# A change to a kernel

A Trainium2 kernel in raw Bass. Each change is traced through the code before it is run; then its result is given, and at the end why.

## The inputs

From the reference program:

~~~python
D_MODEL = 1024
BATCH = 1
SEQ = 4096
DEPTH = 1
DEC_BATCH = 1
DEC_SEQ = 32
PAST_LEN = 4096
CHUNK = 64
D_MIX = D_MODEL
D_A = D_MIX // 2
D_B = D_MIX - D_A
CONV_A = 3
CONV_B = 31
RMS_EPS = 1e-6
LN_EPS = 1e-5
D_IN = 4 * D_A + 3 * D_B
SPLITS = [D_A, 2 * D_A, 3 * D_A, 4 * D_A, 4 * D_A + D_B, 4 * D_A + 2 * D_B]
kernel_name = "hybrid_shortconv_conformerconv_stream_step"
_drawn_inputs = setup_inputs
def setup_inputs(seed: int = 0) -> dict:
    key = jax.random.key(seed)
    ks = jax.random.split(key, 14)
    f32 = jnp.float32
    return {
        "x_prompt": jax.random.normal(ks[0], (BATCH, SEQ, D_MODEL), f32),
        "x_sample": jax.random.normal(ks[1], (DEC_BATCH, DEC_SEQ, D_MODEL), f32),
        "state_conv_a": jax.random.normal(ks[2], (DEPTH, DEC_BATCH, CONV_A - 1, D_A), f32),
        "state_conv_b": 0.5 * jax.random.normal(ks[3], (DEPTH, DEC_BATCH, CONV_B - 1, D_B), f32),
        "norm_g": 1.0 + 0.02 * jax.random.normal(ks[4], (DEPTH, D_MODEL), f32),
        "w_in": jax.random.normal(ks[5], (DEPTH, D_MODEL, D_IN), f32) * D_MODEL ** -0.5,
        "conv_a_w": jax.random.normal(ks[6], (DEPTH, CONV_A, D_A), f32) * CONV_A ** -0.5,
        "conv_b_w": jax.random.normal(ks[7], (DEPTH, CONV_B, D_B), f32) * CONV_B ** -0.5,
        "conv_b_bias": 0.02 * jax.random.normal(ks[8], (DEPTH, D_B), f32),
        "ln_b_g": 1.0 + 0.02 * jax.random.normal(ks[9], (DEPTH, D_B), f32),
        "ln_b_b": 0.02 * jax.random.normal(ks[10], (DEPTH, D_B), f32),
        "w_out": jax.random.normal(ks[11], (DEPTH, D_MIX, D_MODEL), f32) * D_MIX ** -0.5,
        "final_norm_g": 1.0 + 0.02 * jax.random.normal(ks[12], (D_MODEL,), f32),
    }
def setup_inputs(seed=0):
    import zlib
    import numpy as np
    out = dict(_drawn_inputs(seed))
    spreads = {}
    factors = {'conv_b_bias': 6.37, 'ln_b_g': 8.0, 'ln_b_b': 8.0, 'final_norm_g': 2.888}
    for name, (base, spread) in spreads.items():
        noise = np.random.default_rng([zlib.crc32(name.encode()), seed]).standard_normal(out[name].shape)
        drawn = base * np.exp(spread * noise) if base else spread * noise
        out[name] = __import__('jax').numpy.asarray(drawn.astype(out[name].dtype))
    for name, factor in factors.items():
        out[name] = (out[name] * factor).astype(out[name].dtype)
    return out
~~~

## The kernel

This version passes the check below. Parts that the changes do not touch are left out, as marked.

~~~python
import concourse.bass as bass
from concourse import mybir
from contextlib import ExitStack
F32 = mybir.dt.float32
F32R = mybir.dt.float32r
I32 = mybir.dt.int32
ALU = mybir.AluOpType
ACT = mybir.ActivationFunctionType
P = 128
D = 1024
KC = D // P
DA = 512
JT = DA // P
SEQ, SAMPLE = 4096, 32
# ... lines 15 to 19 left out
TB = 460
# ... lines 21 to 24 left out
STAT_ROWS = TB // STAT_COLS
HALF = KC // 2
# ... lines 27 to 32 left out
UNITS = 5
PERIODS = UNITS * G14
# ... lines 35 to 53 left out
P1, P5, P6, P2, P7, P3, P4 = range(7)
# ... lines 55 to 113 left out
def tap_plan():
    todo = [(job, k) for job in range(JOBS) for k in range(KB)]
    before, after, end = {}, {}, {}
    for n in range(PERIODS):
        quota = tap_quota(n)
        before[n], after[n] = [], []
        for part, limit in ((before[n], min(4, quota)), (after[n], quota)):
            while todo and len(before[n]) + len(after[n]) < limit:
                job, k = todo[0]
                made = period_of("ga", job // JT, job % JT) + 1
# ... lines 124 to 132 left out
OB = 512
RT = OB // P
OBLOCKS = SEQ // OB
PAIRS = SEQ // (2 * P)
ACC_BANK, STAT_BANK, SQUARE_BANK = 6, 7, 6
# ... lines 138 to 141 left out
RAW_E, RAW_F, STAGE = 1, 2, 3
OUT_FORMS = [P1, P2, P3, P5, P7, P6, P4]
# ... lines 144 to 148 left out
def form_step(n):
    e, j = divmod(n - II - 1, FORM_PERIODS)
    return (e, j) if 0 <= e < JT and j < len(OUT_FORMS) else None
def form_done(e, j):
    return len(OUT_FORMS) * e + j + 1
def build_program(nc, A):
    ctx = ExitStack()
    with ctx:
        def sb(name, shape, dt=F32, scope=ctx):
            return scope.enter_context(nc.sbuf_tensor(name, shape, dt))
# ... lines 159 to 162 left out
        def sem(name):
            return ctx.enter_context(nc.semaphore(name))
# ... lines 165 to 182 left out
        minus_half = sb("minus_half", [P, 1])
        eps = sb("rms_eps", [P, 1])
# ... lines 185 to 191 left out
        ssq = sb("half_row_mean_sq", [P, 4])
        mean_sq = sb("row_mean_sq_eps", [P, 4])
        rstd = sb("rstd", [P, 2])
# ... lines 195 to 201 left out
        spread = sb("rstd_spread", [P, TB + 4], F32, early)
# ... lines 203 to 215 left out
        oa = sb("out_a", [P, JT, OB])
# ... lines 217 to 230 left out
        ps = ctx.enter_context(nc.psum_tensor("ps", [P, 8, 512], F32))
# ... lines 232 to 355 left out
        ln = sem("ln_steps")
# ... lines 357 to 359 left out
        ln_cols_sum = sem("ln_columns_summed")
        ln_cols_var = sem("ln_columns_var")
        ln_cols_rstd = sem("ln_columns_rstd")
# ... lines 363 to 369 stand in the diff
        h_sq = sem("h_halves_squared")
        h_part = sem("h_mean_square_parts")
        h_rstd = sem("h_rstd")
# ... lines 373 to 389 left out
        def wait_tile(eng, n, t):
# ... lines 391 to 394 left out
            else:
                eng.wait_ge(product_done, product(n, P4))
        def wait_evacuated(eng, n, t):
            if kind(n) == "zz" or t in (0, 2):
                eng.wait_ge(act_made, ACT_AT[n, TILE_QUARTER[t]])
            else:
                eng.wait_ge(dve_made, DVE_AT[n, F2[kind(n)] + ("1" if t == 1 else "2")])
# ... lines 402 to 471 left out
        def ln_event(L, step):
            at = {"centre": 1, "squares": 3, "normalised": 4}
            if L == 0:
                return at.get(step, 6)
            return 6 + 5 * (L - 1) + at.get(step, 5)
# ... lines 477 to 480 left out
        def wait_out_a(eng, m):
            if m == 0:
                eng.wait_ge(oa_first_in, 16)
            else:
                eng.wait_ge(oa_in, 16 * (m // 2 + 1))
        def out_a(m):
            if m == 0:
                return oa_first[:, :, 0:P], oa_first[:, :, P:2 * P]
            at = 2 * P * (m % 2)
            return oa[:, :, at:at + P], oa[:, :, at + P:at + 2 * P]
        def out_b(m):
            at = 2 * P * (m % 2)
            rows = cb[m // 2 % 2]
            return rows[:, :, at:at + P], rows[:, :, at + P:at + 2 * P]
        def form_at(m, i):
            return 7 * m + i
        def form_part(m, i, part, f32=False):
            place = (FORMS_F32 if f32 else FORMS)[form_at(m, i) % FORM_PLACES]
            return place[:, part, :].rearrange("p (e t) -> p e t", e=JT)
        def wait_form_free(eng, m, i):
            f = form_at(m, i)
            if f >= FORM_PLACES:
                eng.wait_ge(out_done, f - FORM_PLACES + 1)
            elif f < 5:
                eng.wait_ge(half_done, 52 + f)
# ... lines 506 to 538 stand in the diff
            chan = lambda t: t.rearrange("(j p) k -> p j k", p=P)
            consts = [(wb[:, :, :], chan(A["conv_b_w"])), (wa[:, :, :], chan(A["conv_a_w"])),
# ... lines 541 to 567 left out
            def spread_rstd(w, b):
# ... lines 569 to 573 left out
                sp.dma_start(spread[:, 0:TB], rstd_d[:, at:at + TB].to_broadcast([P, TB])).then_inc(x_spread, 16)
# ... lines 575 to 651 left out
            def spill(n):
# ... lines 653 to 655 left out
                def stored(first):
                    part = sets[:, s, first:first + blocks, :].rearrange("p b t -> p (b t)")
# ... lines 658 to 694 left out
            def first_loads(g, c):
# ... lines 696 to 701 left out
                if g == 11 and c in (0, 2):
                    if c == 0:
# ... lines 704 to 706 left out
                        sp.wait_ge(ln, ln_event(0, "squares"))
# ... lines 708 to 719 left out
            def load_x_rows(m):
                if m >= 2:
                    sp.wait_ge(y_out[m % 2], 32 * (m // 2))
                if m == PAIRS:
# ... lines 724 to 727 left out
            def store_y(m, t):
                sp.wait_ge(y_done, 2 * m + t + 1)
# ... lines 730 to 737 stand in the diff
                sp.wait_ge(ln, ln_event(L - 1, "gated"))
                w = ln_width(L)
# ... lines 740 to 747 stand in the diff
            for r in range(4):
                src = A["xT"][0, :, r // 2].rearrange("p (k t) -> p k t", t=TB)
# ... lines 750 to 766 left out
            sp.dma_start(spread[:, 0:TB], rstd_d[:, at:at + TB].to_broadcast([P, TB])).then_inc(first_rstd_in, 16)
# ... lines 768 to 821 left out
            for s in range(2):
                sp.wait_ge(spill_ab[s], ab_sent(PERIODS - 2 + s))
                sp.wait_ge(spill_dc[s], dc_sent(PERIODS - 2 + s))
# ... lines 825 to 830 left out
            sp.dma_start(fgain[:, :], A["final_norm_g"].to_broadcast([P, D])).then_inc(fg_in, 16)
            for m in range(PAIRS):
                L = m // 2
                for i in range(7):
# ... lines 835 to 845 left out
                    if t == 12 and L + 2 <= OBLOCKS:
                        load_zb(L + 2)
            for t in range(2):
                store_y(PAIRS - 1, t)
# ... lines 850 to 852 left out
            for s in range(2):
                sp.wait_ge(y_out[s], 16 * PAIRS)
        @block.gpsimd
        def _(pool):
            pool.memset(ones[:, :], 1.0).then_inc(ready0, 1)
            pool.memset(eps[:, :], RMS_EPS).then_inc(ready0, 1)
            pool.memset(ln_eps[:, :], LN_EPS).then_inc(ready0, 1)
            pool.memset(minus_half[:, :], -0.5).then_inc(ready0, 1)
            pool.memset(mean_w_f32[:, :], 1.0 / DA).then_inc(ready0, 1)
            pool.memset(ident[:, :], 0.0).then_inc(ready0, 1)
# ... lines 863 to 877 stand in the diff
                pool.tensor_tensor(mean_sq[rows, 0:1], ssq[rows, 0:1], eps[rows, :], ALU.add).then_inc(last_ms, 1)
                pool.wait_ge(last_ms, 1)
                pool.wait_ge(last_sq, 2)
                pool.tensor_tensor(mean_sq[rows, 2:3], ssq[rows, 1:2], mean_sq[rows, 0:1], ALU.add).then_inc(last_ms, 1)
                pool.wait_ge(last_ms, 2)
                pool.tensor_tensor(rstd[rows, 0:1], mean_sq[rows, 2:3], minus_half[rows, :], ALU.pow).then_inc(last_rstd, 1)
            def x_row_rstd(b, count):
# ... lines 885 to 889 left out
                pool.tensor_tensor(x_rs[0:STAT_ROWS, cols], x_var[0:STAT_ROWS, cols],
                                   minus_half[0:STAT_ROWS, :].to_broadcast([STAT_ROWS, STAT_COLS]),
                                   ALU.pow).then_inc(x_rstd, 1)
            def x_mean_square(w, b):
                cols = slice(STAT_COLS * b, STAT_COLS * (b + 1))
                pool.wait_ge(row_sq, 8 * (w - 1) + STAT_COLS * (b + 1))
                pool.tensor_tensor(x_var[0:STAT_ROWS, cols], x_sq_sum[0:STAT_ROWS, cols],
                                   eps[0:STAT_ROWS, :].to_broadcast([STAT_ROWS, STAT_COLS]), ALU.add).then_inc(x_ms, 1)
            def x_scale(w, e):
                pool.wait_ge(x_gain, 16 * (w - 1) + e + 1)
                pool.wait_ge(x_spread, 16 * stat_count(w, e // KC))
                part = st[:, e // HALF, e % HALF, :]
                pool.tensor_tensor(part, part, spread[:, 0:TB], ALU.mult).then_inc(x_scaled, 1)
# ... lines 903 to 914 left out
            def weight_sums(g):
# ... lines 916 to 922 left out
                pool.tensor_tensor(low(4), w21, w22, ALU.add).then_inc(w_sum, 1)
# ... lines 924 to 990 left out
            def last_quarter(n):
# ... lines 992 to 994 left out
                pool.tensor_tensor(sets[:, s, QC, :], sets[:, s, QC, :], sets[:, s, QD, :],
                                   ALU.add).then_inc(c22_made, 1)
            def sums(L):
                w, s = ln_width(L), L % 2
                pool.wait_ge(cb_in[s], cb_arrived(L))
                if L == 0:
                    pool.wait_ge(wr_out, 16 * FORM_STEPS)
                else:
                    pool.wait_ge(ln, ln_event(L - 1, "gated" if L == 1 else "squares"))
                pool.tensor_tensor(ta[:, :, 0:w], cb[s][:, 0:2, 0:w], cb[s][:, 2:4, 0:w],
                                   ALU.add).then_inc(ln_sum, 1)
                pool.wait_ge(ln_sum, 2 * L + 1)
                pool.tensor_tensor(ta[:, 0, 0:w], ta[:, 0, 0:w], ta[:, 1, 0:w], ALU.add).then_inc(ln_sum, 1)
            def sum_low(L):
                w = ln_width(L)
                pool.wait_ge(ln_sum_hi, L + 1)
                pool.tensor_tensor(ta_split[:, 0, 0:w], ta[:, 0, 0:w], ta_split[:, 1, 0:w].bitcast(F32),
                                   ALU.subtract).then_inc(ln_sum_lo, 1)
            def column_rstd(L):
                c = col_tiles(L)
                pool.wait_ge(ln_cols_var, L + 1)
                pool.tensor_tensor(rstd_cols[:, 0:c], var_cols[:, 0:c], minus_half[:, :].to_broadcast([P, c]),
                                   ALU.pow).then_inc(ln_cols_rstd, 1)
            def out_form_step(e, j):
# ... lines 1019 to 1021 left out
                made = ring_f32[:, STAGE, 1, :]
                of = {P1: b11, P2: b21, P3: b22, P5: made, P7: b12, P6: b11, P4: b21}[OUT_FORMS[j]]
                if j < 3:
                    pool.wait_ge(wr_in, 32 * (e + 1))
                else:
# ... lines 1027 to 1031 left out
                    x, y, op = {3: (b12, b11, ALU.subtract), 4: (b22, b12, ALU.subtract), 5: (b12, b11, ALU.add),
                                6: (b21, b11, ALU.subtract)}[j]
                    pool.tensor_tensor(of, x, y, op).then_inc(wr_sum, 1)
                    pool.wait_ge(wr_sum, JT * e + j - 2)
# ... lines 1036 to 1048 stand in the diff
                pool.tensor_tensor(sample_rows[:, part, 0:SAMPLE], (cb[0] if x else oa)[:, :, 0:SAMPLE],
                                   sample_rows[:, part, SAMPLE:2 * SAMPLE].bitcast(F32), ALU.subtract).then_inc(sample_lo, 1)
            x_row_rstd(0, 1)
            pool.wait_ge(first_row_sq, STAT_COLS)
            pool.tensor_tensor(x_var[0:STAT_ROWS, STAT_COLS:2 * STAT_COLS], x_sq_sum[0:STAT_ROWS, STAT_COLS:2 * STAT_COLS],
                               eps[0:STAT_ROWS, :].to_broadcast([STAT_ROWS, STAT_COLS]), ALU.add).then_inc(x_ms, 1)
# ... lines 1055 to 1079 left out
            for n in range(III, PERIODS):
# ... lines 1081 to 1086 left out
                if g == 5:
                    sum_low(0)
                for part in range(3):
                    for r in late_split(n, part):
                        late_low(r)
                    if part == 0 and g == 10:
                        column_rstd(0)
                if g == 4:
                    sums(0)
                if g == 13:
                    form_low(0, P1)
# ... lines 1098 to 1133 stand in the diff
            def first_square(r):
                act.wait_ge(first_x_in[r], 16)
                act.activation(first_squares[:, 2 * r:2 * r + 2, :], st[:, r // 2, 2 * (r % 2):2 * (r % 2) + 2, :],
                               ACT.Square, scale=RMS_SCALE).then_inc(first_sq, 1)
            def first_mean_square():
                act.wait_ge(first_stat, 1)
                act.activation(x_var[0:STAT_ROWS, 0:STAT_COLS], first_stats, ACT.Identity,
                               bias=eps[0:STAT_ROWS, :]).then_inc(x_ms, 1)
            def first_row_square(c):
                act.wait_ge(first_rows_in[c], 16)
                part = first_rows[0:STAT_ROWS, c, :]
                act.activation(part, part, ACT.Square, scale=RMS_SCALE,
# ... lines 1146 to 1151 left out
            def times_gain(w, e):
# ... lines 1153 to 1155 left out
                part = st[:, x, e % HALF, :]
                act.activation(part, part, ACT.Copy, scale=gain[:, k:k + 1]).then_inc(x_gain, 1)
# ... lines 1158 to 1166 left out
            def weight_high(g, p):
                if p < 2:
                    wait_chunks_free(act, g)
                    act.wait_ge(w_in[p][g % 2], 16 * (g // 2 + 1))
                    of = raw_weights(g, p)
                else:
                    act.wait_ge(w_sum, 4 * g + 2 * p - 2)
                    of = chunks(g, 2 * p, 2 * p + 2, True)[:, :, 1, :]
                act.activation(chunks(g, 2 * p, 2 * p + 2)[:, :, 0, :], of, ACT.Copy).then_inc(
# ... lines 1176 to 1186 left out
            def form_high(w, i):
# ... lines 1188 to 1192 left out
                for h in range(2):
                    k = slice(2 * h, 2 * h + 2)
                    of = xf_f32[:, i, HALF + 2 * h:HALF + 2 * h + 2, :] if src[2] is None else st[:, src[2], k, :]
                    act.activation(xf[:, i, k, :], of, ACT.Copy).then_inc(xf_hi, 1)
            def x8_high(r):
                act.wait_ge(x_scaled, 48 + 4 * (r // 2) + 4)
                act.wait_ge(product_done, product(III - 1, P1))
# ... lines 1200 to 1210 left out
            def copy(n, i, quarter, copied):
                bank = set_banks(n)[0 if i == P5 else 2]
                act.wait_ge(product_done, product(n, i))
                act.activation(sets[:, n % 2, quarter, :], ps[:, bank, 0:TB], ACT.Copy).then_inc(copied, 1)
            def gate_in_place(n):
# ... lines 1216 to 1218 left out
                for x, name in enumerate(act_ops(n)):
# ... lines 1220 to 1223 left out
                    else:
                        act.wait_ge(c22_made, n - II + 1)
                        src = ps[:, set_banks(n)[2], 0:TB] if name == "D" else q
                        if name == "D":
                            act.wait_ge(product_done, product(n, P4))
                        act.activation(q, src, FUNC[kind(n)]).then_inc(act_made, 1)
            def out_form_high(e, j):
                f = form_done(e, j) - 1
                need(act, wr_out, 16 * f)
                if j < 3:
                    act.wait_ge(wr_in, 32 * (e + 1))
                else:
                    act.wait_ge(wr_sum, JT * e + j - 2)
                of = {P1: ring_f32[:, RAW_E, 0, :], P2: ring_f32[:, RAW_F, 0, :], P3: ring_f32[:, RAW_F, 1, :],
                      P5: ring_f32[:, STAGE, 1, :], P7: ring_f32[:, RAW_E, 1, :], P6: ring_f32[:, RAW_E, 0, :],
# ... lines 1239 to 1254 stand in the diff
                    act.wait_ge(out_done, 7 * PAIRS - FORM_PLACES + 1)
                    act.wait_ge(oa_in, 16 * (OBLOCKS + 1))
                else:
                    act.wait_ge(ln, ln_event(OBLOCKS, "gated"))
                part = slice(JT * x, JT * (x + 1))
                act.activation(sample_rows[:, part, SAMPLE:2 * SAMPLE], (cb[0] if x else oa)[:, :, 0:SAMPLE],
                               ACT.Copy).then_inc(sample_hi, 1)
            def squares(L):
                w, s = ln_width(L), L % 2
                act.wait_ge(ln, ln_event(L, "centre"))
                act.activation(tb[:, :, 0:w], cb[s][:, 0:2, 0:w], ACT.Square).then_inc(ln_sq, 1)
                act.wait_ge(ln_mean, L + 1)
                act.activation(ta[:, :, 0:w], cb[s][:, 2:4, 0:w], ACT.Square).then_inc(ln_sq, 1)
            def sum_high(L):
                w = ln_width(L)
                act.wait_ge(ln_sum, 2 * L + 2)
                act.activation(ta_split[:, 1, 0:w], ta[:, 0, 0:w], ACT.Copy).then_inc(ln_sum_hi, 1)
# ... lines 1272 to 1276 left out
            def silus(L):
                w, s = ln_width(L), L % 2
                act.wait_ge(ln, ln_event(L, "normalised"))
                for j in range(JT):
                    act.activation(cb[s][:, j, 0:w], cb[s][:, j, 0:w], ACT.Silu, scale=ln_g[:, j:j + 1],
                                   bias=ln_b[:, j:j + 1]).then_inc(ln_silu, 1)
            def half_square(m, i):
                row, half = OUT_ADDS[i]
                act.wait_ge(h_add, added(m, i))
                if m == 0:
                    act.wait_ge(taps_done, KB * JOBS)
                need(act, h_sq, 4 * m + [P2, P7, P3, P4].index(i))
                act.activation(ps[:, SQUARE_BANK, :], h_part_of(m, i), ACT.Square, scale=RMS_SCALE,
                               accum_out=ssq[:, 2 * row + (half if row == 0 else 1 - half):
                                             2 * row + (half if row == 0 else 1 - half) + 1]).then_inc(h_sq, 1)
# ... lines 1292 to 1344 left out
            for n in range(II, III):
# ... lines 1346 to 1357 left out
                if begins:
                    form_high(unit(n), P3)
# ... lines 1360 to 1365 left out
                copy(n, P6, QB, copied_b)
                if begins:
                    form_high(unit(n), P4)
                if ends and w < 4:
                    form_high(w, P5)
# ... lines 1371 to 1382 stand in the diff
                g = n - III
                for r in late_split(n, 0):
                    late_high(r)
                if n == III:
                    gate_in_place(n - 1)
                if g == 5:
                    sum_high(0)
                if g == 12:
                    for r in late_split(n, 1):
                        late_high(r)
                    silus(0)
# ... lines 1394 to 1402 left out
                if g == 7:
                    squares(0)
                if g == 12:
                    form_high_of(0, P1)
            for m in range(PAIRS):
                for i in range(7):
                    if m == 0 and i == 0:
                        form_high_of(0, P5)
# ... lines 1411 to 1443 stand in the diff
            half_square(PAIRS - 1, P4)
            def sum_of_high(h):
                act.wait_ge(last_half, h + 1)
                act.wait_ge(last_h, 3 * h + 1)
                act.activation(last_x[:, DA * h:DA * (h + 1)], ps[SAMPLE:2 * SAMPLE, LAST_BANKS[h][1], :],
# ... lines 1449 to 1455 stand in the diff
                               scale=RMS_SCALE, accum_out=ssq[0:SAMPLE, h:h + 1]).then_inc(last_sq, 1)
            sum_of_high(0)
# ... lines 1458 to 1462 left out
            act.activation(last_gained[:, DA:], last_gained[:, DA:], ACT.Copy, scale=rstd[0:SAMPLE, 0:1]).then_inc(last_y, 1)
        @block.vector
        def _(dve):
            def first_sums():
                sq = first_squares
                for r in range(1, 4):
                    dve.wait_ge(first_sq, r + 1)
                    need(dve, first_sum, r - 1)
                    dve.tensor_tensor(sq[:, 0:2], sq[:, 0:2], sq[:, 2 * r:2 * r + 2], ALU.add).then_inc(first_sum, 1)
                dve.wait_ge(first_sum, 3)
                dve.tensor_tensor(sq[:, 0:1], sq[:, 0:1], sq[:, 1:2], ALU.add).then_inc(first_sum, 1)
            def first_x_scale(b, ks=range(KC)):
# ... lines 1475 to 1481 left out
                for k in ks:
# ... lines 1483 to 1486 left out
                    part = st[:, 2 * b + k // HALF, k % HALF, :]
                    dve.scalar_tensor_tensor(part, part, gain[:, k:k + 1], rs, ALU.mult, ALU.mult).then_inc(x01_scaled, 1)
            def first_x_low(b, rs):
                w = 2 if b else 1
                for r in rs:
                    dve.wait_ge(x01_hi, x01_parts(b, r))
                    k = w * r
                    dve.tensor_tensor(standing_x(b, 1, k, k + w), st[:, 2 * b + k // HALF, k % HALF:k % HALF + w, :],
                                      standing_x(b, 0, k, k + w).bitcast(F32), ALU.subtract).then_inc(x01_lo, 1)
# ... lines 1496 to 1519 left out
            def form_low(w, i):
                dve.wait_ge(xf_hi, 14 * (w - 1) + 2 * HI_ORDER.index(i) + 2)
                src = {P1: 0, P2: 1, P3: 3, P7: 2, P6: 0, P4: 1}.get(i)
                of = xf_f32[:, P5, HALF:, :] if i == P5 else st[:, src, :, :]
                dve.tensor_tensor(xf[:, i, HALF:, :], of, xf[:, i, 0:HALF, :].bitcast(F32),
                                  ALU.subtract).then_inc(xf_lo, 1)
# ... lines 1526 to 1631 left out
            def tap(job, k):
                uu, j = job // JT, job % JT
                w = ACC_W[uu]
                window, part = v[:, job % 2, k:k + w], acc_ps[:, 0:w]
# ... lines 1636 to 1639 left out
                if k == 0:
                    n = period_of("ga", uu, j)
                    after(n, dve_ops(n)[-1])
                    dve.wait_ge(pool_made, POOL_AT[n, {0: "zero", 4: "edge"}.get(uu, "v2")])
                    dve.tensor_scalar(part, window, wb[:, j, 0:1], bias_b[:, j:j + 1], ALU.mult,
                                      ALU.add).then_inc(taps_done, 1)
                else:
                    dve.scalar_tensor_tensor(dst, window, wb[:, j, k:k + 1], part, ALU.mult,
                                             ALU.add).then_inc(taps_done, 1)
# ... lines 1649 to 1651 left out
            def centre(L):
                w, s = ln_width(L), L % 2
                dve.wait_ge(ln_mean, L + 1)
                mean = ps[:, STAT_BANK, 0:w].unsqueeze(1).to_broadcast([P, JT, w])
                dve.tensor_tensor(cb[s][:, :, 0:w], cb[s][:, :, 0:w], mean, ALU.subtract).then_inc(ln, 1)
            def square_sums(L):
                w = ln_width(L)
                dve.wait_ge(ln_sq, 2 * L + 2)
                dve.tensor_tensor(tb[:, :, 0:w], tb[:, :, 0:w], ta[:, :, 0:w], ALU.add).then_inc(ln, 1)
                dve.wait_ge(ln, ln_event(L, "centre") + 1)
                dve.tensor_tensor(tb[:, 0, 0:w], tb[:, 0, 0:w], tb[:, 1, 0:w], ALU.add).then_inc(ln, 1)
            def normalise(L):
                w, s = ln_width(L), L % 2
                dve.wait_ge(ln_var, L + 1)
                rs = ps[:, STAT_BANK, 0:w].unsqueeze(1).to_broadcast([P, JT, w])
                dve.tensor_tensor(cb[s][:, :, 0:w], cb[s][:, :, 0:w], rs, ALU.mult).then_inc(ln, 1)
            def first_gate():
                dve.wait_ge(zb_in, 32)
                dve.wait_ge(ln_silu, 4)
                for h, part in enumerate((ta, tb[:, :, :])):
                    js = slice(2 * h, 2 * h + 2)
                    dve.tensor_tensor(cb0[:, js, :], cb0[:, js, :], part, ALU.mult).then_inc(ln, 1)
            def gate(L):
                w, s = ln_width(L), L % 2
# ... lines 1676 to 1699 stand in the diff
            first_x_scale(0, [0])
            for k in range(1, KC):
# ... lines 1702 to 1759 left out
            for n in range(III, PERIODS):
# ... lines 1761 to 1767 left out
                if n - III in first_ln:
                    first_ln[n - III](0)
# ... lines 1770 to 1776 stand in the diff
                to = h_part_of(m, i)
                dve.wait_ge(out_done, added(m, i))
                if i in (P1, P5, P6, P4):
                    dve.wait_ge(x_rows_in[m % 2], 32 * (m // 2 + 1))
                else:
# ... lines 1782 to 1788 stand in the diff
                dve.scalar_tensor_tensor(rows, rows, rstd[:, t:t + 1], fgain[:, :], ALU.mult, ALU.mult).then_inc(y_done, 1)
            def last_sums():
                dve.wait_ge(x_rows_in[0], 32 * (PAIRS // 2) + 16)
                for h in range(2):
# ... lines 1793 to 1795 left out
                    dve.tensor_tensor(to, ps[0:SAMPLE, cross, :], last_x[:, half], ALU.add).then_inc(last_h, 1)
                    dve.wait_ge(last_half, h + 1)
                    dve.wait_ge(last_h, 3 * h + 1)
                    dve.tensor_tensor(to, ps[0:SAMPLE, main, :], to, ALU.add).then_inc(last_h, 1)
                    dve.wait_ge(last_high, h + 1)
                    dve.wait_ge(last_h, 3 * h + 2)
                    dve.tensor_tensor(to, to, last_x[:, half], ALU.add).then_inc(last_h, 1)
# ... lines 1803 to 1805 left out
                    dve.tensor_tensor(last_gained[:, half], last_rows[:, half], fgain[0:SAMPLE, half],
                                      ALU.mult).then_inc(last_g, 1)
# ... lines 1808 to 1814 stand in the diff
                        add_product(m, i - 1)
                    elif m:
# ... lines 1817 to 1832 stand in the diff
            last_sums()
            dve.wait_ge(last_g, 1)
            dve.wait_ge(last_rstd, 1)
            dve.tensor_scalar(last_gained[:, 0:DA], last_gained[:, 0:DA], rstd[0:SAMPLE, 0:1], None,
                              ALU.mult).then_inc(last_y, 1)
        @block.tensor
        def _(pe):
# ... lines 1840 to 1880 left out
            def strassen_product(n, i):
                q = 7 * (n - II) + i
                b3, b2, b1 = set_banks(n)
# ... lines 1884 to 1937 left out
            def mean(L):
# ... lines 1939 to 1979 left out
            for n in range(III, PERIODS):
                if n == III + 7:
                    pe.wait_ge(mean_w_ready, 1)
                    pe.wait_ge(taps_done, KB * 4 * JT)
                    mean(0)
# ... lines 1985 to 1989 left out
                late_tile(n, 1)
            def out_weights(i, e):
# ... lines 1992 to 2006 stand in the diff
                terms = []
                for e in range(JT):
                    cols = slice(P * e, P * (e + 1))
                    terms.append((place[:, 0, cols], place[:, 1, cols], *out_weights(i, e)))
                split_product(ps[:, bank_of_product(m, i), :], terms, i in (P1, P5, P2), True,
                              i not in (P1, P5, P2)).then_inc(out_done, 1)
            def sample_product(h):
                cross, main = LAST_BANKS[h]
                parts = [(e, i, e) for e in range(JT) for i in ((P1, P5) if h else (P1,))]
                parts += [(JT + e, P3 if h else P2, e) for e in range(JT)]
                for x, (row, i, e) in enumerate(parts):
                    mm = pe.matmul(ps[0:SAMPLE, cross, :], sample_rows[:, row, SAMPLE:2 * SAMPLE], out_weights(i, e)[1],
                                   start=x == 0, stop=x == len(parts) - 1)
                mm.then_inc(last_cross, 1)
                for x, (row, i, e) in enumerate(parts):
                    mm = pe.matmul(ps[0:2 * SAMPLE, main, :], sample_rows[:, row, 0:2 * SAMPLE], out_weights(i, e)[0],
                                   start=x == 0, stop=x == len(parts) - 1)
                mm.then_inc(last_half, 1)
            for m in range(PAIRS):
                for i in range(7):
                    if ln_now(m, i, "mean"):
                        mean(m // 2 + 1)
                    if ln_now(m, i, "columns"):
                        column_sums(m // 2 + 1)
                    if ln_now(m, i, "spread"):
# ... lines 2032 to 2038 stand in the diff
def kernel(**inputs):
    import numpy as _np
# ... lines 2041 to 2083 left out
~~~

## The check

Each version is built for the chip and then run in the instruction-level simulator with its race detector on. The run must end, and the outputs must be finite and agree with the reference within bounds. A version can fail by a data race, a semaphore race, a deadlock, NaN or inf, wrong values, a read of memory that it has not written, or a refusal by the build. The simulator fills memory that was never written with NaN and refuses most reads of bytes that still belong to an earlier tile.

## Change 1, to the kernel above

~~~diff
--- before.py
+++ after.py
@@ -363,7 +363,8 @@
         ln_silu = sem("ln_silu")
         sums_made = sem("out_in_form_sums")
         form_hi = sem("out_in_form_hi")
-        form_lo = sem("out_in_form_lo")
+        raw_lo = sem("out_in_raw_lo")
+        sum_lo = sem("out_in_sum_lo")
         out_done = sem("out_products")
         x_rows_in = [sem(f"x_rows_in_{s}") for s in range(2)]
         h_add = sem("h_added")
@@ -506,33 +507,28 @@
             elif f < 7:
                 eng.wait_ge(half_done, 4 * G14)
             else:
-                eng.wait_ge(form_lo, form_at(0, P1) + 1)
-                eng.wait_ge(sums_made, 4)
+                eng.wait_ge(raw_lo, 1)
+                eng.wait_ge(sums_made, 3)
+        def raw_low_made(m, i):
+            return 3 * m + {P1: 1, P2: 2, P4: 3}[i]
+        def sum_made(m, i):
+            return 4 * m + {P5: 1, P6: 2, P7: 3, P3: 4}[i]
         def added(m, i):
             return 7 * m + i + 1
-        def out_banks(m):
-            return (2, 0, 1) if m % 2 else (5, 4, 3)
         def bank_of_product(m, i):
-            b1, b3, b2 = out_banks(m)
-            return {P5: b3, P3: b3, P2: b2}.get(i, b1)
+            return {P5: 4, P3: 4, P2: 3}.get(i, 2 if m % 2 else 5)
+        def sum_bank(x):
+            return ps[:, x, :].rearrange("p (e t) -> p e t", e=JT)
         def h_part_of(m, i):
             row, half = OUT_ADDS[i]
             return hrow[m % 2][:, row, DA * half:DA * (half + 1)]
+        LN_SLOT = {"sums": 1, "sum_low": 3, "mean": 4, "centre": 4, "squares": 5, "square_sums": 6, "columns": 8,
+                   "spread": 10, "normalise": 10, "silus": 11, "gate": 12}
         def ln_slot(L, step):
-            if L == 1:
-                return {"sums": 1, "sum_low": 3, "mean": 4, "centre": 4, "squares": 5, "square_sums": 6, "columns": 7,
-                        "spread": 8, "normalise": 9, "silus": 10, "gate": 11}[step]
-            return {"mean": 1, "centre": 2, "squares": 3, "square_sums": 4, "columns": 5, "spread": 7,
-                    "normalise": 9, "silus": 10, "gate": 11}.get(step)
+            return 5 if L == 1 and step in ("mean", "centre") else LN_SLOT[step]
         def ln_now(m, i, step):
             L = m // 2 + 1
             return L <= OBLOCKS and ln_slot(L, step) == 7 * (m % 2) + i
-        def sums_now(m, i, step):
-            if m < 2 and ln_slot(1, step) == 7 * m + i:
-                return 1
-            if m // 2 + 2 <= OBLOCKS and 7 * (m % 2) + i == {"sums": 11, "sum_low": 13}[step]:
-                return m // 2 + 2
-            return None
         block = ctx.enter_context(nc.Block())
         @block.sync
         def _(sp):
@@ -730,8 +726,8 @@
                 sp.dma_start(rows_of(2 * m + t, "y"), hrow[m % 2][:, t, :]).then_inc(y_out[m % 2], 16)
             def load_cb(L):
                 if L >= 2:
-                    sp.wait_ge(form_lo, form_at(2 * L - 3, P4) + 1)
-                    sp.wait_ge(sums_made, 4 * (2 * L - 3) + 4)
+                    sp.wait_ge(raw_lo, raw_low_made(2 * L - 3, P4))
+                    sp.wait_ge(sums_made, sum_made(2 * L - 3, P3))
                 w = ln_width(L)
                 sp.dma_start(cb[L % 2][:, :, 0:w], columns_of(conv_d, L, w)).then_inc(cb_in[L % 2], 16)
             def load_zb(L):
@@ -740,8 +736,8 @@
                 sp.dma_start(zb[:, :, 0:w], columns_of(zb_d, L, w)).then_inc(zb_in, 16)
             def load_out_a(L):
                 if L >= 1:
-                    sp.wait_ge(form_lo, form_at(2 * L - 1, P1) + 1)
-                    sp.wait_ge(sums_made, 4 * (2 * L - 1) + 4)
+                    sp.wait_ge(raw_lo, raw_low_made(2 * L - 1, P1))
+                    sp.wait_ge(sums_made, sum_made(2 * L - 1, P7))
                 first = 2 * P if L == 0 else 0
                 w = ln_width(L)
                 sp.dma_start(oa[:, :, first:w], columns_of(outa_d, L, w)[:, :, first:]).then_inc(oa_in, 16)
@@ -863,15 +859,16 @@
             pool.wait_ge(ready0, 6)
             pool.affine_select(out=ident[:, :], in_=ident[:, :], compare_op=ALU.not_equal, fill=1.0,
                                base=0, pattern=[[-1, P]], channel_multiplier=1).then_inc(ready0, 1)
-            def row_rstd(m, t):
-                pool.wait_ge(h_sq, 4 * m + 1 + t)
-                part, total = mean_sq[:, t:t + 1], mean_sq[:, 2 + t:3 + t]
-                pool.tensor_tensor(part, ssq[:, 2 * t:2 * t + 1], eps[:, :], ALU.add).then_inc(h_part, 1)
-                pool.wait_ge(h_sq, 4 * m + 3 + t)
-                pool.wait_ge(h_part, 2 * (2 * m + t) + 1)
-                pool.tensor_tensor(total, ssq[:, 2 * t + 1:2 * t + 2], part, ALU.add).then_inc(h_part, 1)
-                pool.wait_ge(h_part, 2 * (2 * m + t) + 2)
-                pool.tensor_tensor(rstd[:, t:t + 1], total, minus_half[:, :], ALU.pow).then_inc(h_rstd, 1)
+            def row_rstd(m):
+                two = lambda a: a.to_broadcast([P, 2])
+                part, total = mean_sq[:, 0:2], mean_sq[:, 2:4]
+                pool.wait_ge(h_sq, 4 * m + 2)
+                pool.tensor_tensor(part, ssq[:, 0:4:2], two(eps[:, :]), ALU.add).then_inc(h_part, 1)
+                pool.wait_ge(h_sq, 4 * m + 4)
+                pool.wait_ge(h_part, 2 * m + 1)
+                pool.tensor_tensor(total, ssq[:, 1:4:2], part, ALU.add).then_inc(h_part, 1)
+                pool.wait_ge(h_part, 2 * m + 2)
+                pool.tensor_tensor(rstd[:, :], total, two(minus_half[:, :]), ALU.pow).then_inc(h_rstd, 1)
             def last_row_rstd():
                 rows = slice(0, SAMPLE)
                 pool.wait_ge(last_sq, 1)
@@ -1036,13 +1033,10 @@
                 pool.wait_ge(wr_hi, form_done(e, j))
                 pool.tensor_tensor(low, of, high, ALU.subtract).then_inc(wr_lo, 1)
             def form_low(m, i):
-                f = form_at(m, i)
-                pool.wait_ge(form_hi, f + 1)
-                if i in (P5, P6):
-                    pool.wait_ge(sums_made, 4 * m + (2 if i == P5 else 3))
-                of = {P1: out_a(m)[0], P2: out_b(m)[0], P4: out_b(m)[1]}.get(i)
-                pool.tensor_tensor(form_part(m, i, 1), form_part(m, i, 1, True) if of is None else of,
-                                   form_part(m, i, 0).bitcast(F32), ALU.subtract).then_inc(form_lo, 1)
+                pool.wait_ge(form_hi, form_at(m, i) + 1)
+                of = {P1: out_a(m)[0], P2: out_b(m)[0], P4: out_b(m)[1]}[i]
+                pool.tensor_tensor(form_part(m, i, 1), of, form_part(m, i, 0).bitcast(F32),
+                                   ALU.subtract).then_inc(raw_lo, 1)
             def sample_low(x):
                 pool.wait_ge(sample_hi, x + 1)
                 part = slice(JT * x, JT * (x + 1))
@@ -1098,36 +1092,24 @@
             for m in range(PAIRS):
                 for i in range(7):
                     if m and i == 0:
-                        row_rstd(m - 1, 0)
-                        form_low(m, P7)
-                        row_rstd(m - 1, 1)
+                        row_rstd(m - 1)
                     if m == 0 and i == 0:
-                        form_low(0, P5)
-                        form_low(0, P6)
                         form_low(0, P2)
-                        form_low(0, P7)
-                    if i == 1:
-                        form_low(m, P3)
+                    if ln_now(m, i, "sums"):
+                        sums(m // 2 + 1)
+                    if ln_now(m, i, "columns"):
+                        column_rstd(m // 2 + 1)
                     if i == 2:
                         form_low(m, P4)
-                    if m + 1 < PAIRS:
-                        if i == 4:
-                            form_low(m + 1, P1)
-                        if i == 5:
-                            form_low(m + 1, P5)
-                        if i == 6:
-                            form_low(m + 1, P6)
-                            form_low(m + 1, P2)
-                    if ln_now(m, i, "columns"):
-                        column_rstd(m // 2 + 1)
-                    if sums_now(m, i, "sums") is not None:
-                        sums(sums_now(m, i, "sums"))
-                    if sums_now(m, i, "sum_low") is not None:
-                        sum_low(sums_now(m, i, "sum_low"))
+                    if ln_now(m, i, "sum_low"):
+                        sum_low(m // 2 + 1)
+                    if m + 1 < PAIRS and i == 4:
+                        form_low(m + 1, P1)
+                    if m + 1 < PAIRS and i == 6:
+                        form_low(m + 1, P2)
             sample_low(0)
             sample_low(1)
-            for t in range(2):
-                row_rstd(PAIRS - 1, t)
+            row_rstd(PAIRS - 1)
             last_row_rstd()
         @block.scalar
         def _(act):
@@ -1239,16 +1221,15 @@
                       P4: ring_f32[:, RAW_F, 0, :]}[OUT_FORMS[j]]
                 act.activation(ring[:, STAGE, 0, :], of, ACT.Copy).then_inc(wr_hi, 1)
             def form_high_of(m, i):
-                of = {P1: out_a(m)[0], P2: out_b(m)[0], P4: out_b(m)[1]}.get(i)
-                if of is None:
-                    act.wait_ge(sums_made, 4 * m + {P5: 1, P6: 2, P3: 3, P7: 4}[i])
-                    of = form_part(m, i, 1, True)
-                else:
-                    wait_form_free(act, m, i)
-                    if i == P1:
-                        wait_out_a(act, m)
-                    else:
-                        act.wait_ge(ln, ln_event(m // 2, "gated"))
+                wait_form_free(act, m, i)
+                if i in (P5, P6, P7, P3):
+                    act.wait_ge(sums_made, sum_made(m, i))
+                elif i == P1:
+                    wait_out_a(act, m)
+                else:
+                    act.wait_ge(ln, ln_event(m // 2, "gated"))
+                of = {P1: out_a(m)[0], P2: out_b(m)[0], P4: out_b(m)[1], P5: sum_bank(0), P7: sum_bank(0),
+                      P6: sum_bank(1), P3: sum_bank(1)}[i]
                 act.activation(form_part(m, i, 0), of, ACT.Copy).then_inc(form_hi, 1)
             def sample_high(x):
                 if x == 0:
@@ -1371,12 +1352,12 @@
                     form_high(w, P2)
                 squares_of_rows(n)
                 gains(n)
-                if form_step(n):
-                    out_form_high(*form_step(n))
                 wait_c_free(act, n)
                 copy(n, P7, QC, copied_c)
                 if ends and w < 4:
                     form_high(w, P6)
+                if form_step(n):
+                    out_form_high(*form_step(n))
             for r in late_split(III - 1, 2):
                 late_high(r)
             for n in range(III, PERIODS):
@@ -1411,33 +1392,33 @@
                         form_high_of(0, P6)
                         form_high_of(0, P2)
                         form_high_of(0, P7)
+                        form_high_of(0, P3)
                     if m and i == 0:
                         half_square(m - 1, P3)
                         half_square(m - 1, P4)
-                    if i == 0:
-                        form_high_of(m, P3)
                     if i == 1:
                         form_high_of(m, P4)
-                    if sums_now(m, i, "sum_low") is not None:
-                        sum_high(sums_now(m, i, "sum_low"))
-                    if ln_now(m, i, "squares"):
-                        squares(m // 2 + 1)
+                    if ln_now(m, i, "sum_low"):
+                        sum_high(m // 2 + 1)
                     if ln_now(m, i, "columns"):
                         column_var(m // 2 + 1)
                     if m + 1 < PAIRS and i == 4:
                         form_high_of(m + 1, P1)
-                    if i == 5:
-                        half_square(m, P2)
+                    if ln_now(m, i, "silus"):
+                        silus(m // 2 + 1)
                     if m + 1 < PAIRS and i == 5:
                         form_high_of(m + 1, P5)
                         form_high_of(m + 1, P6)
+                    if i == 5:
+                        half_square(m, P2)
+                    if ln_now(m, i, "squares"):
+                        squares(m // 2 + 1)
                     if i == 6:
                         half_square(m, P7)
                     if m + 1 < PAIRS and i == 6:
                         form_high_of(m + 1, P2)
                         form_high_of(m + 1, P7)
-                    if ln_now(m, i, "silus"):
-                        silus(m // 2 + 1)
+                        form_high_of(m + 1, P3)
             sample_high(0)
             sample_high(1)
             half_square(PAIRS - 1, P3)
@@ -1449,7 +1430,7 @@
                                ACT.Copy).then_inc(last_high, 1)
             def last_square(h):
                 act.wait_ge(last_h, 3 * h + 3)
-                act.wait_ge(h_rstd, 2 * PAIRS)
+                act.wait_ge(h_rstd, PAIRS)
                 act.wait_ge(h_sq, 4 * PAIRS)
                 need(act, last_sq, h)
                 act.activation(ps[0:SAMPLE, SQUARE_BANK, :], last_rows[:, DA * h:DA * (h + 1)], ACT.Square,
@@ -1676,24 +1657,36 @@
                 dve.wait_ge(zb_in, 32 + 16 * L)
                 dve.wait_ge(ln_silu, 4 * L + 4)
                 dve.tensor_tensor(cb[s][:, :, 0:w], cb[s][:, :, 0:w], zb[:, :, 0:w], ALU.mult).then_inc(ln, 1)
-            def form_sums(m, names):
+            def high_made(m, i):
+                dve.wait_ge(form_hi, form_at(m, i) + 1)
+            def first_sums_of(m):
+                (a11, a21), a22 = out_a(m), out_b(m)[1]
+                if m:
+                    high_made(m - 1, P3)
+                    dve.wait_ge(sum_lo, sum_made(m - 1, P3))
+                else:
+                    wait_evacuated(dve, PERIODS - 2, 0)
+                    wait_evacuated(dve, PERIODS - 2, 1)
+                wait_out_a(dve, m)
+                dve.wait_ge(ln, ln_event(m // 2, "gated"))
+                dve.tensor_tensor(sum_bank(0), a21, a22, ALU.add).then_inc(sums_made, 1)
+                dve.wait_ge(sums_made, sum_made(m, P5))
+                dve.tensor_tensor(sum_bank(1), sum_bank(0), a11, ALU.subtract).then_inc(sums_made, 1)
+            def low_of(m, i, x):
+                high_made(m, i)
+                dve.tensor_tensor(form_part(m, i, 1), sum_bank(x), form_part(m, i, 0).bitcast(F32),
+                                  ALU.subtract).then_inc(sum_lo, 1)
+            def first_lows_of(m):
                 a11, a21 = out_a(m)
-                a12, a22 = out_b(m)
-                made = lambda i: form_part(m, i, 1, True)
-                for i in names:
-                    wait_form_free(dve, m, i)
-                    if i == P5:
-                        wait_out_a(dve, m)
-                        dve.wait_ge(ln, ln_event(m // 2, "gated"))
-                        dve.tensor_tensor(made(P5), a21, a22, ALU.add).then_inc(sums_made, 1)
-                    if i == P6:
-                        dve.wait_ge(sums_made, 4 * m + 1)
-                        dve.tensor_tensor(made(P6), made(P5), a11, ALU.subtract).then_inc(sums_made, 1)
-                    if i == P3:
-                        dve.wait_ge(sums_made, 4 * m + 2)
-                        dve.tensor_tensor(made(P3), a12, made(P6), ALU.subtract).then_inc(sums_made, 1)
-                    if i == P7:
-                        dve.tensor_tensor(made(P7), a11, a21, ALU.subtract).then_inc(sums_made, 1)
+                low_of(m, P5, 0)
+                dve.wait_ge(sum_lo, sum_made(m, P5))
+                dve.tensor_tensor(sum_bank(0), a11, a21, ALU.subtract).then_inc(sums_made, 1)
+                low_of(m, P6, 1)
+            def last_lows_of(m):
+                dve.wait_ge(sum_lo, sum_made(m, P6))
+                dve.tensor_tensor(sum_bank(1), out_b(m)[0], sum_bank(1), ALU.subtract).then_inc(sums_made, 1)
+                low_of(m, P7, 0)
+                low_of(m, P3, 1)
             first_ln = {7: centre, 8: square_sums, 11: normalise}
             first_sums()
             weights_low(0)
@@ -1770,7 +1763,7 @@
                 if n - III == 12:
                     first_gate()
                 if n - III == 13:
-                    form_sums(0, [P5, P6])
+                    first_sums_of(0)
                 if n - III != 12:
                     taps(TAPS_AFTER[n])
             def add_product(m, i):
@@ -1782,7 +1775,7 @@
                     dve.wait_ge(h_add, added(m, {P2: P1, P7: P5, P3: P6}[i]))
                 dve.tensor_tensor(to, ps[:, bank_of_product(m, i), :], to, ALU.add).then_inc(h_add, 1)
             def finish_rows(m, t):
-                dve.wait_ge(h_rstd, 2 * m + t + 1)
+                dve.wait_ge(h_rstd, m + 1)
                 if m == 0:
                     dve.wait_ge(fg_in, 16)
                 rows = hrow[m % 2][:, t, :]
@@ -1808,7 +1801,8 @@
             empty_banks(PERIODS - 1)
             finish(PERIODS - 1)
             taps(TAPS_LEFT)
-            form_sums(0, [P3, P7])
+            first_lows_of(0)
+            last_lows_of(0)
             for m in range(PAIRS):
                 for i in range(7):
                     if i:
@@ -1817,16 +1811,19 @@
                         add_product(m - 1, P4)
                     if m and i in (1, 2):
                         finish_rows(m - 1, i - 1)
-                    if ln_now(m, i, "centre"):
-                        centre(m // 2 + 1)
-                    if ln_now(m, i, "square_sums"):
-                        square_sums(m // 2 + 1)
                     if ln_now(m, i, "normalise"):
                         normalise(m // 2 + 1)
                     if ln_now(m, i, "gate"):
                         gate(m // 2 + 1)
                     if m + 1 < PAIRS and i == 5:
-                        form_sums(m + 1, [P5, P6, P3, P7])
+                        first_sums_of(m + 1)
+                        first_lows_of(m + 1)
+                    if ln_now(m, i, "centre"):
+                        centre(m // 2 + 1)
+                    if m + 1 < PAIRS and i == 6:
+                        last_lows_of(m + 1)
+                    if ln_now(m, i, "square_sums"):
+                        square_sums(m // 2 + 1)
             add_product(PAIRS - 1, P4)
             for t in range(2):
                 finish_rows(PAIRS - 1, t)
@@ -1992,15 +1989,18 @@
                 tile = wf4[:, e] if i == P4 else wf[:, i, e]
                 return tile[:, 0, :], tile[:, 1, :]
             def out_product(m, i):
-                pe.wait_ge(form_lo, form_at(m, i) + 1)
+                if i in (P1, P2, P4):
+                    pe.wait_ge(raw_lo, raw_low_made(m, i))
+                else:
+                    pe.wait_ge(sum_lo, sum_made(m, i))
                 if m == 0:
                     pe.wait_ge(wf_in[i], 16 * JT)
-                if m < 2 and i in (P1, P5, P2):
-                    wait_evacuated(pe, *{(0, P1): (PERIODS - 3, 1), (0, P5): (PERIODS - 3, 0), (0, P2): (PERIODS - 1, 1),
-                                         (1, P1): (PERIODS - 1, 0), (1, P5): (PERIODS - 2, 0),
-                                         (1, P2): (PERIODS - 2, 1)}[m, i])
-                elif i == P1:
-                    pe.wait_ge(h_add, added(m - 2, P4))
+                if m == 0 and i in (P1, P5, P2):
+                    wait_evacuated(pe, *{P1: (PERIODS - 3, 1), P5: (PERIODS - 3, 0), P2: (PERIODS - 1, 1)}[i])
+                elif m == 1 and i == P1:
+                    wait_evacuated(pe, PERIODS - 1, 0)
+                elif i in (P1, P5, P2):
+                    pe.wait_ge(h_add, added(m - 2, P4) if i == P1 else added(m - 1, P3 if i == P5 else P2))
                 if i in (P6, P7, P3, P4):
                     pe.wait_ge(h_add, added(m, {P6: P1, P7: P6, P3: P5, P4: P7}[i]))
                 place = FORMS[form_at(m, i) % FORM_PLACES]
@@ -2032,7 +2032,7 @@
                         column_spread(m // 2 + 1)
                     out_product(m, i)
             pe.wait_ge(sample_lo, 2)
-            pe.wait_ge(h_add, added(PAIRS - 2, P4))
+            pe.wait_ge(h_add, added(PAIRS - 1, P3))
             sample_product(0)
             pe.wait_ge(ln, ln_event(OBLOCKS, "normalised"))
             sample_product(1)
~~~

### Trace

1. Hunks in order.
- Semaphores: `form_lo` splits into `raw_lo` (Pool) and `sum_lo` (DVE).
- Helpers: `wait_form_free` thresholds, `raw_low_made`, `sum_made`, `bank_of_product` (banks 2/5, 4, 3), `sum_bank` (banks 0, 1), one LN slot table.
- SP: waits of `load_cb` and `load_out_a`.
- Pool: `row_rstd` does both rows; `form_low` keeps P1, P2, P4; the pair loop is reordered.
- ACT: `form_high_of` reads banks 0/1; `out_form_high` moves; the loop is reordered; `last_square` waits for `PAIRS`.
- DVE: `form_sums` becomes `first_sums_of`, `first_lows_of`, `last_lows_of`; `finish_rows` waits `m + 1`.
- PE: waits of `out_product`, and the wait before `sample_product(0)`.

2. Counts. The order is P1=0, P5=1, P6=2, P2=3, P7=4, P3=5, P4=6. ACT issues P1 (g 12), then P5, P6, P2, P7, P3 at m=0, i=0, and P4 at i=1. Next come (1,P1) at i=4, P5 and P6 at i=5, P2, P7, P3 at i=6, and (1,P4) at i=1 of the next pair. `form_hi` thus equals `form_at+1` throughout. Pool lows go P1, P2, P4: 1, 2, 3, then 4, 5 at m=0, i=4 and 6, and 6 at m=1, i=2, matching `raw_low_made`. DVE sums and lows both run P5, P6, P7, P3, matching `sum_made`. Each semaphore has one incrementing engine, so no wait can be met by another engine's increment.

3. Operands. `sum_bank(1) = sum_bank(0) - a11` has one PSUM input, and so has each low. 4*128 fp32 is 2048 bytes, one bank. Writes to PSUM are fp32. Pool's remaining sources are `out_a` and `out_b` in SBUF, so the ban on GpSimd access to PSUM is kept.

4. Reuse of sum banks. Can P7's write to bank 0 overtake ACT's P5 read? `low_of(m, P5, 0)` first waits `form_hi`, so no. P3 rewrites bank 1 after `sum_lo` for P6, behind the same kind of wait. The next pair starts with `high_made(m - 1, P3)` and `sum_lo`, which closes both banks. The in-place subtraction in bank 1 reads and writes equal addresses.

5. Do ACT and DVE touch bank 0 together? ACT's P5 high waits only `sums_made >= 4m+1`. DVE's P6 sum waits the same count and reads bank 0. Nothing orders those two reads. No byte changes, so it is not a read/write race. However, the Trainium skill's PSUM page says that ScalarE and VectorE reads of one bank and quadrant together collide on silicon. Whether this simulator's detector counts two reads is not shown. The passing tail reads one main bank from ACT at partitions 32-63 and DVE at 0-31, different quadrants, so it settles nothing. This stays an open risk.

6. First use of banks 0 and 1. Old PE waits put (PERIODS-2, 0) at bank 0 and (PERIODS-2, 1) at bank 1. `first_sums_of(0)` now waits for both. The last period's waits belonged to banks 2 and 3. If tile 1 of that period is evacuated by DVE, that must precede the self-wait on DVE; lines 1761 to 1767 are left out. `finish(PERIODS - 1)` after the loop is consistent with the previous period being finished inside it.

7. Deadlock at pair 0. DVE's first sums lie before ACT's P5 and P6. After taps, DVE waits P5 high, makes P7's sum (3), waits P6 high, makes P3's sum (4), then waits P7 and P3. ACT runs P5, P6, P2, P7, P3. No cycle. At (0, i=5) ACT issues (1,P5), (1,P6) before `half_square(0, P2)` and `squares(1)`; DVE needs those highs before `centre(1)`, then `squares(1)` can run.

8. Middle trip, m=3 (L=2). Normalise is slot 10 (i=3), silus slot 11 (i=4), gate slot 12 (i=5). DVE issues `gate(2)` before `first_sums_of(4)`, which needs that gate. ACT's silus precede its P5 high at i=5. `square_sums` at slot 6 follows ACT `squares` at slot 5; columns at 8 and spread at 10 follow. Pool runs sums, sum_low and column_rstd at 1, 3 and 8, the last two behind matching ACT and PE steps. For L=1 the mean and centre move to 5, still ahead of squares' dependents.

9. Loads. Do the last readers of `cb` precede `load_cb(L)`? They are P4 raw and P3 sum of pair 2L-3; both are waited. For `oa`, P1 raw and P7 sum close every read, since P5 and P6 sums come earlier. For form 7, `sums_made >= 3` covers P7's last read of `oa_first`. In the SP loop, `load_zb(L+2)` at slot 12 waits for the gate also at slot 12; that gate needs earlier adds and silus, and no printed later SP transfer.

10. Free form places. DVE no longer calls `wait_form_free`, but its low write follows `high_made`, and ACT's high write followed that wait. Pool has the same chain through `form_hi`.

11. Product banks. Bank 4: P5 of m waits `added(m-1, P3)`. Bank 3: P2 waits `added(m-1, P2)`. Banks 2/5: P1 waits `added(m-2, P4)`, or the evacuation for m=0 and 1. Accumulating P6, P7, P3, P4 keep waits on the previous reader. Old sample product 0 needed only pair PAIRS-2, whose banks were 5, 4, 3. Now 4 and 3 belong to PAIRS-1 too, and `added(PAIRS-1, P3)` covers P2 and P3. `LAST_BANKS` is left out, but its old wait fits this.

12. Row statistics. Squares of P2 and P7 went to columns 0 and 2 (old counts 4m+1+t), P3 and P4 to 1 and 3. Slices `0:4:2` and `1:4:2` match with waits 4m+2 and 4m+4. Overwriting `rstd` is ordered: P4's square follows DVE's finishing of pair m-1. Overwriting `ssq` in pair m+1 follows `finish_rows(m)`, which waits `h_rstd`. `h_part` runs 2m+1, 2m+2; `last_square` waits PAIRS, the new total.

13. Moved `out_form_high`. It now follows P7's copy and P6's high. Could Pool, waiting on `wr_hi`, hold up that copy? The waits of `form_high` and Pool's period order are left out, so this stays open. Nothing printed closes a cycle.

14. Weighing. No printed dependence is missing, and no count disagrees. The riskiest access is the DVE P7 write of bank 0 against ACT's P5 read, closed by `high_made(m, i)` inside `low_of(m, P5, 0)`. The unordered pair of bank 0 reads in step 5 is the main threat, and would show as a bank conflict if reads are compared. The forecast is a pass, with that doubt.

Verdict before the run: it passes the check (chance of passing: 64 in 100).

### Result

The version failed with a data race.

~~~text
PsumBankConflict: PSUM bank conflict (core 0): Activation READ(ps) and the earlier DVE READ(ps) both use PSUM bank 0, partitions 0-31, and nothing orders them: the earlier instruction is DVE instruction #976 and engine Activation is only synchronized with DVE instructions through #975.
Prior Instruction I-7483 : DVE TensorTensor wait:S[out_in_form_sums]>=1 out=[dt.float32@ps_set+512:[[4096, 128], [1, 512]]] in=[dt.float32@ps_set:[[4096, 128], [1, 512]], dt.float32@w_ring_f32_set+6144:[[9216, 128], [256, 4], [1, 128]]] op=AluOpType.subtract  update:S[out_in_form_sums]++1
Current Instruction I-4530 : ACT Activation wait:S[out_in_form_sums]>=1 out=[dt.float32r@w_ring_set+8192:[[9216, 128], [1, 512]]] in=[dt.float32@ps_set:[[4096, 128], [1, 512]], 0, 1, 0] func=ActivationFunctionType.Copy  update:S[out_in_form_hi]++1
~~~

## Trying a fix

Step 5 found this fault. DVE #976 is the P6 subtraction, `sum_bank(1)` from `sum_bank(0)`; the Activation is P5's high copy. Both wait for `sums_made >= 1`, so ACT is ordered only through #975, the P5 sum. P5's copy must wait for P6's count, two.

~~~diff
--- before.py
+++ after.py
@@ -1224,5 +1224,5 @@
                 wait_form_free(act, m, i)
                 if i in (P5, P6, P7, P3):
-                    act.wait_ge(sums_made, sum_made(m, i))
+                    act.wait_ge(sums_made, sum_made(m, P6 if i == P5 else i))
                 elif i == P1:
                     wait_out_a(act, m)
~~~

P5's copy now follows both DVE uses of bank 0, and `low_of(m, P5, 0)` still waits for that copy. P6, P7 and P3 copies already follow the last DVE use of their bank. No cycle appears, because the P6 sum waits only for the P5 sum, already made. A pass is likely; the remaining doubt lies in the later pairs and the tail, which the stopped run never reached, and in the left-out `LAST_BANKS`. Chance of passing: 77 in 100.

The patched version passed the check.

The run confirms that P5's copy behind the P6 sum is enough for the check, and that no later fault of the check was hidden; the patched version was not run on a chip. "P5's copy must wait for P6's count" is stricter than the rule, which asks only that the two reads be ordered; the patch puts the P6 sum first. The patch cures the fault: it orders those two reads and takes back nothing else of the change. In the forecast, "both DVE uses of bank 0" and "the last DVE use of their bank" hold only up to each copy: `low_of` reads the bank afterwards, behind `high_made`.

## Why change 1 failed

Two engines may not use one PSUM bank and quadrant unordered, reads against reads included: the check enforces this and the Trainium skill's PSUM page states it. Before the change the sums stood in SBUF form places, where the rule does not apply. On a chip, overlapping ScalarE and VectorE reads raise `PSUM_COLLISION`, with mostly wrong data; how often this kernel would overlap them is not run.

The trace in hindsight. Step 5 found the exact pair and left it as an open risk: "Whether this simulator's detector counts two reads is not shown." The rule that step 5 itself cited counts reads against reads as collisions on the chip; the first run shows that the detector does so too. Step 14 then named the P7 write as riskiest and wrote "No printed dependence is missing", which step 5 contradicts.

Step 4's "closes both banks" is true of the rewrites it speaks of, but it does not cover two engines reading one value. P6, P7 and P3 are sound: after each of those sums, DVE's next access to that bank waits `high_made` for it, so only P5 has the extra reader. The deadlock that step 13 left open for the moved `out_form_high` did not come true: the patched version keeps that move and passes.

To carry over. When intermediate values move from SBUF to a PSUM bank, list every reader as well as every writer, and check that any two engines' accesses to one bank and quadrant are ordered, two reads included; two waits on the same count order neither reader against the other.
